# A change to a kernel

A Trainium2 kernel in Tile. Each change is traced through the code before it is run; then its result is given, and at the end why.

## The inputs

From the reference program:

~~~python
D_MODEL = 1024
BATCH = 1
SEQ = 256
DEPTH = 2
CHUNK = 64
Q_BLOCK = 128
NORM_EPS = 1e-6
NEG_INF = -1e30
N_EVEN = (DEPTH + 1) // 2
N_ODD = DEPTH // 2
RWKV_HEAD_DIM = 64
RWKV_WIDTH = D_MODEL // 2
RWKV_HEADS = RWKV_WIDTH // RWKV_HEAD_DIM
DECAY_LORA = 64
ICLR_LORA = 64
GATE_LORA = 160
RWKV_GN_EPS = 1e-5 * RWKV_HEAD_DIM
RWKV_SPLITS = (RWKV_WIDTH, 2 * RWKV_WIDTH, 3 * RWKV_WIDTH,
               3 * RWKV_WIDTH + DECAY_LORA, 3 * RWKV_WIDTH + DECAY_LORA + ICLR_LORA)
RWKV_COLS = 3 * RWKV_WIDTH + DECAY_LORA + ICLR_LORA + GATE_LORA
S5_WIDTH = D_MODEL - RWKV_WIDTH
S5_GROUP = 16
S5_GROUPS = S5_WIDTH // S5_GROUP
S5_STATE = 64
S5_DT_MIN = 1e-3
S5_DT_MAX = 1e-1
IN_COLS = RWKV_COLS + S5_WIDTH
MIX_WIDTH = RWKV_WIDTH + S5_WIDTH
DIFF_HEAD_DIM = 64
DIFF_V_DIM = 2 * DIFF_HEAD_DIM
DIFF_HEADS = D_MODEL // DIFF_V_DIM
DIFF_WIDTH = DIFF_HEADS * DIFF_V_DIM
MEM_LEN = 256
MEM_HEADS = 4
MEM_HEAD_DIM = D_MODEL // MEM_HEADS
D_FF = 2816
N_EXPERTS = 8
TOP_K = 2
~~~

The reference program's inputs, by name, type and shape:

~~~text
x: float32 [1, 256, 1024]
mem: float32 [1, 256, 1024]
norm_mix: float32 [2, 1024]
norm_xattn: float32 [2, 1024]
norm_mem: float32 [2, 1024]
norm_ffn: float32 [2, 1024]
xa_w_q: float32 [2, 1024, 1024]
xa_w_kv: float32 [2, 1024, 2048]
xa_q_gain: float32 [2, 256]
xa_k_gain: float32 [2, 256]
xa_w_o: float32 [2, 1024, 1024]
hy_w_in: float32 [1, 1024, 2336]
rw_mu: float32 [1, 1824]
rw_w0: float32 [1, 512]
rw_w_up: float32 [1, 64, 512]
rw_a0: float32 [1, 512]
rw_a_up: float32 [1, 64, 512]
rw_g_up: float32 [1, 160, 512]
rw_k_k: float32 [1, 512]
rw_k_a: float32 [1, 512]
rw_r_k: float32 [1, 8, 64]
rw_ln_w: float32 [1, 512]
rw_ln_b: float32 [1, 512]
s5_lam_re: float32 [1, 32, 64]
s5_lam_im: float32 [1, 32, 64]
s5_log_dt: float32 [1, 32]
s5_b_re: float32 [1, 32, 64, 16]
s5_b_im: float32 [1, 32, 64, 16]
s5_c_re: float32 [1, 32, 16, 64]
s5_c_im: float32 [1, 32, 16, 64]
s5_d: float32 [1, 512]
s5_w_glu: float32 [1, 512, 512]
s5_b_glu: float32 [1, 512]
hy_w_out: float32 [1, 1024, 1024]
ff_w_gate: float32 [1, 1024, 2816]
ff_w_up: float32 [1, 1024, 2816]
ff_w_down: float32 [1, 2816, 1024]
da_w_qkv: float32 [1, 1024, 3072]
da_q_gain: float32 [1, 64]
da_k_gain: float32 [1, 64]
da_lam_q1: float32 [1, 64]
da_lam_k1: float32 [1, 64]
da_lam_q2: float32 [1, 64]
da_lam_k2: float32 [1, 64]
da_sub_gain: float32 [1, 128]
da_w_o: float32 [1, 1024, 1024]
moe_w_router: float32 [1, 1024, 8]
moe_b_router: float32 [1, 8]
moe_w_gate: float32 [1, 8, 1024, 3584]
moe_w_up: float32 [1, 8, 1024, 3584]
moe_w_down: float32 [1, 8, 3584, 1024]
~~~

## The kernel

This version passes the check below. Parts that the changes do not touch are left out, as marked.

~~~python
import math
from contextlib import ExitStack
import concourse.bass as bass
import concourse.tile as tile
from concourse import mybir
from concourse._compat import with_exitstack
F32 = mybir.dt.float32
F32R = mybir.dt.float32r
I32 = mybir.dt.int32
AF = mybir.ActivationFunctionType
ALU = mybir.AluOpType
AX = mybir.AxisListType
PSUM = bass.MemoryType.PSUM
D = 1024
T = 256
# ... lines 16 to 33 left out
                  ("gm0", 8), ("gm1", 8), ("dgq", 1), ("dgk", 1), ("dsub", 1)):
    COLS[_name] = (_at, _at + _n)
    _at += _n
NCOLS = _at
def _layout(spec):
    d, at = {}, 0
    for name, n in spec:
        d[name] = (at, at + n)
        at += n
# ... lines 43 to 49 stand in the diff
    dbg = dbg or {}
    def pool(name, bufs, **kw):
        return ctx.enter_context(tc.tile_pool(name=name, bufs=bufs, **kw))
    const = pool("const", 1)
    sm = pool("sm", 3)
    W = {}
    def scoped(cx, name, bufs, **kw):
        return cx.enter_context(tc.tile_pool(name=name, bufs=bufs, reuse_waits="tile", **kw))
    def weight_pools(cx, raw, split, per=4):
        W["per"] = per
        W["raw"] = scoped(cx, "rawp", raw)
        W["spl"] = scoped(cx, "wp", split)
    ps_fl = pool("ps_fl", 2, space=PSUM)
    cst = const.tile([128, NCONST], F32, name="cst")
    cols = const.tile([128, NCOLS], F32, name="cols")
# ... lines 65 to 67 left out
    def col(name, i=0):
        lo, hi = COLS[name]
        return cols[:, lo + i:lo + i + 1]
# ... lines 71 to 73 left out
    def bcast_row(ap_row, n):
        return bass.AP(tensor=ap_row.tensor, offset=ap_row.offset, ap=[[0, 128], [1, n]])
    def chunks(src, nk=8, cw=512):
        per = W["per"]
        for r in range(0, nk, per):
            raw = W["raw"].tile([128, per * cw], F32, name="raw", tag="raw")
            nc.sync.dma_start(raw, src[:, r * cw:(r + per) * cw])
            for g in range(0, per, 2):
                wh = W["spl"].tile([128, 2 * cw], F32R, name="wh", tag="wh")
                wl = W["spl"].tile([128, 2 * cw], F32R, name="wl", tag="wl")
                rv = raw[:, g * cw:(g + 2) * cw]
                nc.scalar.activation(wh, rv, AF.Copy)
                nc.vector.tensor_tensor(wl, rv, wh, op=ALU.subtract)
                for j in range(2):
                    yield r + g + j, wh[:, j * cw:(j + 1) * cw], wl[:, j * cw:(j + 1) * cw]
    def mm3(out, lt, r, start, stop, **kw):
        nc.tensor.matmul(out, lhsT=lt[0], rhs=r[0], start=start, stop=False, **kw)
        nc.tensor.matmul(out, lhsT=lt[0], rhs=r[1], start=False, stop=False, **kw)
        nc.tensor.matmul(out, lhsT=lt[1], rhs=r[0], start=False, stop=stop, **kw)
    def mm(out, lt, r, start=True, stop=True, **kw):
        nc.tensor.matmul(out, lhsT=lt, rhs=r, start=start, stop=stop, **kw)
    def rsqrt_small(dst, src, n, scale, eps, sm=sm):
        t = sm.tile([128, n], F32, name="rsq", tag="rsq")
        nc.gpsimd.tensor_scalar(t, src, scale, eps, op0=ALU.mult, op1=ALU.add)
        nc.gpsimd.tensor_tensor(dst, t, mhalf[:, :n], op=ALU.pow)
    def norm(src, gain, jp, inplace=False):
        hn = jp.tile([128, D], F32, name="hn", tag="hn")
        ss = sm.tile([128, 1], F32, name="ss", tag="ss")
        nc.scalar.activation(hn, src, AF.Square, accum_out=ss)
        if inplace:
            hn = src
        rs = sm.tile([128, 1], F32, name="rs", tag="rs")
        rsqrt_small(rs, ss, 1, 1.0 / D, EPS)
        nc.vector.scalar_tensor_tensor(hn, src, rs, gain, op0=ALU.mult, op1=ALU.mult)
        return hn
    def transpose_split(src, dh, dl, c0, b, psp, tag, n=8):
        for g in range(0, n, 4):
            pt = psp.tile([128, 4, 128], F32, name="pt", tag=tag)
            for c in range(4):
                nc.tensor.transpose(pt[:, c], src[:, (g + c) * 128:(g + c + 1) * 128], ident)
            s = slice(c0 + g, c0 + g + 4)
            t = slice(b * 128, (b + 1) * 128)
            nc.scalar.activation(dh[:, s, t], pt, AF.Copy)
            nc.vector.tensor_tensor(dl[:, s, t], pt, dh[:, s, t], op=ALU.subtract)
# ... lines 118 to 120 left out
    def norm_T(i, srcs, xtp, jp, psp, inplace=False):
        g = jp.tile([128, D], F32, name="gain", tag="gain")
        nc.sync.dma_start(g, bcast_row(a["gains"][i:i + 1, :], D))
# ... lines 124 to 127 left out
    def tok_linear(xt, wsrc, evac, ntiles, psp, tag):
        for n in range(ntiles):
            p = [psp.tile([128, 512], F32, name="pm", tag=tag) for b in range(2)]
            for k, wh, wl in chunks(wsrc[n]):
                for b in range(2):
                    t = slice(b * 128, (b + 1) * 128)
                    mm3(p[b], (xt[0][:, k, t], xt[1][:, k, t]), (wh, wl), k == 0, k == 7)
            for b in range(2):
                evac(n, b, p[b])
    f2 = "p a b -> p (a b)"
    def bc(x, n):
        return x[:, None, :].to_broadcast([128, n, x.shape[1]])
    cright = ExitStack()
    fkp = scoped(cright, "fkp", 1, side="right")
    frw = scoped(cright, "frw", 2, side="right")
    fwp = scoped(cright, "fwp", 3, side="right")
# ... lines 144 to 155 stand in the diff
    rp = scoped(ca, "rp", 1)
    cs_ = ExitStack()
    sp = scoped(cs_, "sp", 1)
    x0 = sp.tile([128, 2, D], F32, name="x0")
    for b in range(2):
        nc.sync.dma_start(x0[:, b], a["x"][b * 128:(b + 1) * 128, :])
    nc.sync.dma_start(cst, a["consts"])
    xt = norm_T(0, [x0[:, b] for b in range(2)], rp, sp, ps_tr, True)
    nc.sync.dma_start(cols, a["cols"])
    hcst = hk.tile([128, NHCONST], F32, name="hcst")
    nc.sync.dma_start(hcst, a["hconsts"])
    def H(name):
        lo, hi = HCONST[name]
        return hcst[:, lo:hi]
    def feat_linear(src, groups, cw=512):
        for k, wh, wl in chunks(src, 8, cw):
            for p, m0, width, first in groups:
                mm3(p, (wh[:, m0:m0 + width], wl[:, m0:m0 + width]), (xt[0][:, k], xt[1][:, k]),
                    k == 0 and first, k == 7, skip_group_check=True)
    n16 = [0]
    def p16():
        n16[0] += 1
        return s5.tile([128, 16], F32, name=f"s5c{n16[0]}")
    def c16(name):
        lo, hi = COLS[name]
        return cols[:, lo:hi]
    gts, gstt, gtt = nc.gpsimd.tensor_scalar, nc.vector.scalar_tensor_tensor, nc.gpsimd.tensor_tensor
    rho, fr, fh, fl = [p16() for _ in range(4)]
    halfpi = s5.tile([128, 1], F32, name="halfpi")
    cpad = s5.tile([128, 2, 16, 32], F32, name="cpad")
    sbw = s5.tile([128, 2, 4, 128], F32, name="sbw")
    nc.sync.dma_start(sbw, a["s5_b"])
    def s5_constants():
# ... lines 189 to 206 left out
        gstt(fl, fh, -PI_A, rr, op0=ALU.mult, op1=ALU.add)
        gstt(fl, fh, -(PI_B + PI_C), fl, op0=ALU.mult, op1=ALU.add)
        gts(fl, fl, 1.0 / TWO_PI, None, op0=ALU.mult)
# ... lines 210 to 233 left out
        nc.sync.dma_start(scw, a["s5_c"])
# ... lines 235 to 238 left out
        gtt(x1, scw[:, 0], b16(cr), op=ALU.mult)
        gtt(x2, scw[:, 1], b16(ci), op=ALU.mult)
        for o in (0, 1):
            s = slice(o * 64, o * 64 + 64)
            gtt(cpad[s, 0, :, o * 16:o * 16 + 16], x1[s], x2[s], op=ALU.subtract)
        gtt(x1, scw[:, 0], b16(ci), op=ALU.mult)
        gtt(x2, scw[:, 1], b16(cr), op=ALU.mult)
        for o in (0, 1):
            s = slice(o * 64, o * 64 + 64)
# ... lines 248 to 255 stand in the diff
                wh = fwp.tile([128, 512], F32R, name="fwh", tag="fwh")
                wl = fwp.tile([128, 512], F32R, name="fwl", tag="fwl")
                rv = raw[:, j * 512:(j + 1) * 512]
                if gain is None:
                    nc.scalar.activation(wh, rv, AF.Copy)
                    nc.vector.tensor_tensor(wl, rv, wh, op=ALU.subtract)
                else:
                    g = col(gain, r + j)
                    nc.scalar.activation(wh, rv, AF.Copy, scale=g)
                    nc.vector.scalar_tensor_tensor(wl, rv, g, wh, op0=ALU.mult, op1=ALU.subtract)
                yield r + j, wh, wl
# ... lines 267 to 270 left out
    def memory_norm():
        for b in range(2):
# ... lines 273 to 283 left out
            transpose_split(mem, mth, mtl, 0, b, ps_fl, "fl")
    def memory_kv(l):
# ... lines 286 to 288 left out
        nc.gpsimd.tensor_tensor(gg, cols[:, lo:hi], cols[:, lo2:hi2], op=ALU.mult)
        for n in range(4):
            p = [ps_fl.tile([128, 512], F32, name="pf", tag="fl") for b in range(2)]
            for k, wh, wl in fchunks(a["wkv"][4 * l + n], 8, f"gm{l}"):
                for b in range(2):
                    t = slice(b * 128, (b + 1) * 128)
                    mm3(p[b], (mth[:, k, t], mtl[:, k, t]), (wh, wl), k == 0, k == 7)
            for b in range(2):
# ... lines 297 to 302 left out
                for j in range(2):
                    js = slice(j * 256, j * 256 + 256)
# ... lines 305 to 307 left out
                for j in range(2):
                    js = slice(j * 256, j * 256 + 256)
                    nc.scalar.activation(kx[:, js], p[b][:, js], AF.Copy, scale=rs[:, j:j + 1])
                pt = ps_fl.tile([128, 2, 2, 128], F32, name="ptf", tag="fl")
# ... lines 312 to 317 left out
    def low_priority(fn, by=100000):
        at = tc.cur_priority
# ... lines 320 to 326 left out
    cs_.close()
    zp = scoped(ca, "zp", 2)
    wk = scoped(ca, "wk", 5)
    low_priority(memory_work)
    wlr = rp.tile([128, 512], F32, name="wlr")
    nc.sync.dma_start(wlr[0:64], a["w_up"])
    nc.sync.dma_start(wlr[64:128], a["a_up"])
    gup = rp.tile([128, 2, 512], F32, name="gup")
    nc.sync.dma_start(gup[:, 0], a["g_up"][0:128, :])
    nc.sync.dma_start(gup[0:32, 1], a["g_up"][128:160, :])
    hcol = rk.tile([128, 12], F32, name="hcol")
    w0c = COLS["w0"][0]
    nc.vector.tensor_scalar(hcol[:, 0:8], cols[:, w0c:w0c + 8], 0.5, None, op0=ALU.mult)
    bgc = COLS["b_glu"][0]
    nc.vector.tensor_scalar(hcol[:, 8:12], cols[:, bgc:bgc + 4], 0.5, None, op0=ALU.mult)
# ... lines 342 to 344 left out
    for o in (0, 1):
        s = slice(o * 64, o * 64 + 64)
        nc.gpsimd.tensor_copy(rksel[s, :, o:o + 1], cols[s, rkc:rkc + 4, None])
    uT = s5.tile([128, 4, T], F32, name="uT")
    yb = uT
    def s5_scan():
        iota = C("iota")
        for m in range(4):
            py = ps_s5.tile([128, T], F32, name="py", tag="s5")
            for q in range(4):
                j = 4 * m + q
                rows = slice(32 * q, 32 * q + 32)
                ta = s5w.tile([128, T], F32, name="ta", tag="ta")
                tb_ = s5w.tile([128, T], F32, name="tb", tag="tb")
                sc = s5w.tile([128, 2, T], F32, name="scs", tag="scs")
# ... lines 360 to 363 left out
                gstt(ta, iota, jc(fl), tb_, op0=ALU.mult, op1=ALU.subtract)
# ... lines 365 to 368 left out
                pbu = ps_s5.tile([128, 2, T], F32, name="pbu", tag="s5")
                for ri in range(2):
                    mm(pbu[:, ri], sbw[rows, ri, m], uT[rows, m])
                xc = s5w.tile([128, 2, T], F32, name="xc", tag="xc")
                z = s5w.tile([128, 2, T], F32, name="zz", tag="zz")
# ... lines 374 to 385 left out
                for ri in range(2):
                    mm(py[rows], cpad[:, ri, j], xc[:, ri], ri == 0, ri == 1)
            nc.vector.scalar_tensor_tensor(yb[:, m], uT[:, m], col("s5_d", m), py, op0=ALU.mult, op1=ALU.add)
            t1 = s5w.tile([128, T], F32, name="t1", tag="ta")
# ... lines 390 to 394 left out
    p = [ps_mm.tile([128, 2, T], F32, name="pm", tag="mm") for _ in range(2)]
    feat_linear(a["hy"][3], [(p[m // 2][:, m % 2], m * 128, 128, m % 2 == 0) for m in range(4)])
# ... lines 397 to 399 left out
    zm = rp.tile([128, 3, T + 1], F32, name="zm")
    nc.gpsimd.memset(zm[:, :, 0:1], 0.0)
    p = [ps_mm.tile([128, 512], F32, name="pm", tag="mm") for _ in range(2)]
    feat_linear(a["hy_m"], ((p[0][:, 0:T], 0, 128, True), (p[0][:, T:], 128, 128, False),
# ... lines 404 to 406 left out
    def project(n):
        z = zp.tile([128, 4, T + 1], F32, name="z", tag="z")
        nc.gpsimd.memset(z[:, :, 0:1], 0.0)
        p = [ps_mm.tile([128, 2, T], F32, name="pm", tag="mm") for _ in range(2)]
        feat_linear(a["hy"][n], [(p[m // 2][:, m % 2], m * 128, 128, m % 2 == 0) for m in range(4)])
# ... lines 412 to 422 left out
    zr = rp.tile([128, 3, T], F32, name="zr")
    for i, (mu, width) in enumerate((("mu_wa", 128), ("mu_g0", 128), ("mu_g1", 32))):
# ... lines 425 to 428 left out
    sg = rp.tile([128, 2, T], F32, name="sg")
# ... lines 430 to 433 left out
    for b in range(2):
        tb = slice(b * 128, (b + 1) * 128)
        pg = ps_mm.tile([128, 512], F32, name="pm", tag="mm")
        mm(pg, sg[:, 0, tb], gup[:, 0], True, False)
        mm(pg, sg[0:32, 1, tb], gup[0:32, 1], False, True)
# ... lines 439 to 441 left out
    for br, dst in ((0, lw), (1, av)):
        s = slice(br * 64, br * 64 + 64)
        for m2 in range(2):
            p = ps_mm.tile([128, 2, T], F32, name="pm", tag="mm")
# ... lines 446 to 458 left out
    nc.vector.tensor_tensor_scan(cs.rearrange(f2), rst.rearrange(f2), lw.rearrange(f2), 0.0, op0=ALU.mult, op1=ALU.add)
# ... lines 460 to 473 left out
    for b in range(2):
        for p_ in range(4):
            mm(pk[:, b, 2 * p_:2 * p_ + 2], sq[:, p_, b * 128:(b + 1) * 128], H("sel2"))
    rs = rp.tile([128, 2, 8], F32, name="rs_kk")
    t = sm.tile([128, 2, 8], F32, name="t_kk", tag="t_kk")
    nc.vector.tensor_scalar(t, pk, 1e-24, None, op0=ALU.max)
    nc.gpsimd.tensor_tensor(rs, t, mhalf[:, 0:16].rearrange("p (a b) -> p a b", a=2), op=ALU.pow)
    pr = ps_tr.tile([128, 2, 128], F32, name="pr", tag="tr")
    for b in range(2):
# ... lines 483 to 489 stand in the diff
            mm(p[:, j], sel8[0:8, 2 * m2 + j], rst_)
        s = slice(2 * m2, 2 * m2 + 2)
        nc.vector.tensor_tensor(kk[:, s], kk[:, s], p, op=ALU.mult)
    bt = rk.tile([128, 4, T], F32, name="bt")
    nc.gpsimd.tensor_tensor(bt, av, en, op=ALU.mult)
    nc.vector.tensor_tensor(bt, bt, kk, op=ALU.mult)
    ka = w4("ka")
    for m in range(4):
# ... lines 498 to 515 left out
    def tokmajor(src, name):
        d = rk.tile([128, 2, 512], F32, name=name)
        for b in range(2):
            p = ps_tr.tile([128, 4, 128], F32, name="pt", tag="tr")
            for m in range(4):
                nc.tensor.transpose(p[:, m], src[:, m, b * 128:(b + 1) * 128], ident)
            nc.scalar.activation(d[:, b], p.rearrange(f2), AF.Copy)
        return d
    vtk = tokmajor(v, "vtk")
    ktk = tokmajor(kt, "ktk")
    btk = tokmajor(bt, "btk")
    ca.close()
# ... lines 528 to 544 stand in the diff
    bd32 = H("bd32").rearrange("p (a c) -> p a c", a=4)
    bd64 = H("bd64").rearrange("p (a c) -> p a c", a=2)
    hs = lambda hd: slice(hd * 64, hd * 64 + 64)
    def head_matrices(b, q, xs0, os0):
        tb = slice(b * 128, (b + 1) * 128)
        def ps(*shape):
            return ps_bm.tile([128, *shape], F32, name="pm", tag="bm")
        n2 = u4.tile([128, 4, 2, 128], F32, name="n2", tag="n2")
        arb = u4.tile([128, 4, 128], F32, name="arb", tag="arb")
        a2 = u1.tile([128, 4, 2, 128], F32, name="a2", tag="a2")
        for j in range(4):
            hd = 4 * q + j
            p_, o = hd // 2, (hd % 2) * 64
            s = slice(o, o + 64)
            p = ps(4, 128)
            mm(p[:, 0], ar[s, p_, 0, tb], bt[s, p_, tb])
            mm(p[:, 1], bt[s, p_, tb], ar[s, p_, 1, tb])
            mm(p[:, 2:4], kt[s, p_, tb], ar[s, p_, :, tb])
            nc.vector.tensor_tensor(n2[:, j], p[:, 0:1].to_broadcast([128, 2, 128]), mask_n, op=ALU.mult)
            nc.vector.tensor_tensor(arb[:, j], p[:, 1], mask_a[:, 0], op=ALU.mult)
            nc.vector.tensor_tensor(a2[:, j], p[:, 2:4], mask_a[:, 1:3], op=ALU.mult)
        for i, dst in ((0, xs0), (1, os0)):
            p = ps(256)
            for j in range(4):
                mm(p[:, hs(j)], a2[:, j, i], vtk[:, b, hs(4 * q + j)])
            nc.scalar.activation(dst[:, q * 256:(q + 1) * 256], p, AF.Copy)
        yield
        w, yd = H("eye32")[:, None, :].to_broadcast([128, 4, 32]), None
        for l in range(5):
            p = ps(4, 32)
            for j in range(4):
                mm(p[:, j], n2[:, j, 0], w[:, j])
            qq = u4.tile([128, 4, 32], F32, name="qq", tag="qq")
            nc.vector.tensor_tensor(qq, p, bc(lev[:, l], 4), op=ALU.mult)
            yield
            if l:
                p = ps(4, 32)
                for j in range(4):
                    mm(p[:, j], yd[:, j], qq[:, j])
                nc.vector.tensor_tensor(w, w, p, op=ALU.add)
# ... lines 585 to 593 stand in the diff
            yd = u4.tile([128, 4, 128], F32, name="yd", tag="yd")
            nc.scalar.activation(yd, p, AF.Copy)
            yield
        w64 = u4.tile([128, 4, 2, 32], F32, name="w64", tag="w64")
        nc.vector.tensor_tensor(w64, w[:, :, None, :].to_broadcast([128, 4, 2, 32]),
                                bd64[:, None].to_broadcast([128, 4, 2, 32]), op=ALU.mult)
# ... lines 600 to 608 stand in the diff
        yt = u4.tile([128, 4, 64], F32, name="yt", tag="yt")
        nc.vector.tensor_tensor(yt, w64.rearrange("p a b c -> p a (b c)"), p, op=ALU.add)
        return arb, yt
    def all_matrices():
        xo = [[u2.tile([128, 512], F32, name=n, tag=n) for n in ("xs0", "os0")] for _ in range(2)]
        gens = {(b, q): head_matrices(b, q, *xo[b]) for b in range(2) for q in range(2)}
        res = {}
        while len(res) < 4:
            for k, g in gens.items():
                if k not in res:
                    try:
                        next(g)
                    except StopIteration as e:
# ... lines 622 to 630 stand in the diff
            tcs = slice(step * 64, step * 64 + 64)
            if step:
                px = ps_bm.tile([128, 512], F32, name="pm", tag="bm")
                for p_ in range(4):
                    mm(px[rows, p_ * 128:p_ * 128 + 128], ar[:, p_, 0, tcs], states[step][:, p_])
                nc.vector.tensor_tensor(xs0[rows], xs0[rows], px[rows], op=ALU.add)
            pu = ps_bm.tile([128, 512], F32, name="pm", tag="bm")
            for hd in range(8):
                mm(pu[rows, hs(hd)], yts[hd // 4][rows, hd % 4], xs0[rows, hs(hd)])
            nc.scalar.activation(us[rows], pu[rows], AF.Copy, scale=-1.0)
            if step < 3:
                pS = ps_bm.tile([128, 4, 128], F32, name="pm", tag="bm")
                for p_ in range(4):
                    ps_ = slice(p_ * 128, p_ * 128 + 128)
                    mm(pS[:, p_], ktk[rows, b, ps_], vtk[rows, b, ps_], start=True, stop=False)
                    mm(pS[:, p_], btk[rows, b, ps_], us[rows, ps_], start=False, stop=True)
                sn, so = rs2.tile([128, 4, 128], F32, name="S", tag="S"), states[step]
                states[step + 1] = sn
                for p_ in range(4):
                    dc = ec[:, p_, step, 64:65]
# ... lines 651 to 657 stand in the diff
            step = 2 * b + c
            rows = slice(c * 64, c * 64 + 64)
            if step:
                for p_ in range(4):
                    mm(po[rows, p_ * 128:p_ * 128 + 128], ar[:, p_, 1, step * 64:step * 64 + 64], states[step][:, p_],
                       start=False, stop=True, skip_group_check=True)
        g8 = lambda x: x.rearrange("p (h v) -> p h v", h=8)
        b8 = lambda x: x[:, :, None].to_broadcast([128, 8, 64])
        oc = os0
        nc.vector.tensor_tensor(oc, oc, po, op=ALU.add)
        st = sm.tile([128, 8], F32, name="st", tag="st8")
        nc.vector.tensor_reduce(st, g8(oc), axis=AX.X, op=ALU.add)
        nc.vector.tensor_scalar(st, st, 1.0 / 64, None, op0=ALU.mult)
        nc.vector.tensor_tensor(g8(oc), g8(oc), b8(st), op=ALU.subtract)
        sqo = u1.tile([128, 512], F32, name="sqo", tag="sqo")
        nc.scalar.activation(sqo, oc, AF.Square)
        vs = sm.tile([128, 8], F32, name="vs", tag="st8")
        nc.vector.tensor_reduce(vs, g8(sqo), axis=AX.X, op=ALU.add)
        rso = sm.tile([128, 8], F32, name="rso", tag="st8")
# ... lines 677 to 692 stand in the diff
        nc.vector.scalar_tensor_tensor(gl, yb, 0.5, gh, op0=ALU.mult, op1=ALU.subtract)
        p = [ps_s5.tile([128, 2, T], F32, name="pm", tag="s5") for _ in range(2)]
        for k, wh, wl in fchunks(a["w_glu"], 4):
            for m in range(4):
                ms = slice(m * 128, m * 128 + 128)
                mm3(p[m // 2][:, m % 2], (wh[:, ms], wl[:, ms]), (gh[:, k], gl[:, k]),
                    k == 0 and m % 2 == 0, k == 3, skip_group_check=True)
        for m in range(4):
            t1 = s5w.tile([128, T], F32, name="t1", tag="ta")
# ... lines 702 to 707 left out
        nc.scalar.activation(ymix_h[:, 4:8], yb, AF.Copy)
        nc.vector.tensor_tensor(ymix_l[:, 4:8], yb, ymix_h[:, 4:8], op=ALU.subtract)
    s5_gate()
    cx.close()
    ce = ExitStack()
    hp = ctx.enter_context(tc.tile_pool(name="hp", bufs=1, reuse_waits="tile"))
    h = hp.tile([128, 2, D], F32, name="h")
    for b in range(2):
        nc.sync.dma_start(h[:, b], a["x"][b * 128:(b + 1) * 128, :])
    hb = [h[:, b] for b in range(2)]
    def add_h(n, b, p):
        s = slice(n * 512, (n + 1) * 512)
        nc.vector.tensor_tensor(h[:, b, s], h[:, b, s], p, op=ALU.add)
    ep = lambda name, bufs: scoped(ce, name, bufs)
# ... lines 722 to 729 stand in the diff
    aw = ep("aw", 2)
    def dump(name):
        if name in dbg:
            for b in range(2):
                nc.sync.dma_start(dbg[name][b * 128:(b + 1) * 128, :], h[:, b])
    def cross_attention(l):
        kT = kvp.tile([128, 2, 2, 4, 128], F32, name="kT", tag="kT")
        vm = kvp.tile([128, 2, D], F32, name="vm", tag="vm")
        for i in range(4):
            nc.sync.dma_start(kT[:, i // 2, i % 2].rearrange(f2), kdr[l][i])
# ... lines 740 to 742 left out
        def evac(n, b, p):
            qx = aw.tile([128, 512], F32, name="qx", tag="kx")
            ss = sm.tile([128, 2], F32, name="ssq", tag="ss2")
            for j in range(2):
                js = slice(j * 256, j * 256 + 256)
# ... lines 748 to 778 left out
            po = ps_tr.tile([128, 4, 128], F32, name="pt", tag="tr")
            for j in range(2):
                for e in range(2):
                    c0 = (2 * n + j) * 256 + e * 128
                    for mc in range(2):
                        mm(po[:, 2 * j + e], vm[:, mc, c0:c0 + 128], pT[:, 2 * j + mc], mc == 0, mc == 1)
            s, t = slice(4 * n, 4 * n + 4), slice(b * 128, (b + 1) * 128)
            nc.scalar.activation(ot[0][:, s, t], po, AF.Copy)
            nc.vector.tensor_tensor(ot[1][:, s, t], po, ot[0][:, s, t], op=ALU.subtract)
        tok_linear(xt, a["wq"][2 * l:2 * l + 2], evac, 2, ps_mm, "mm")
        tok_linear(ot, a["wo"][2 * l:2 * l + 2], add_h, 2, ps_mm, "mm")
    def dense_ffn():
        xt = norm_T(6, hb, xtp, jp, ps_tr)
        pd = [[ps_mm.tile([128, 512], F32, name="pm", tag="mm") for _ in range(2)] for _ in range(2)]
        def down(i, hh, hl):
            for c, wh, wl in chunks(a["wdn"][i], 4):
                kk, half = c // 2, c % 2
                for b in range(2):
                    t = slice(b * 128, (b + 1) * 128)
                    mm3(pd[b][half], (hh[:, kk, t], hl[:, kk, t]), (wh, wl), i == 0 and kk == 0, i == 10 and kk == 1)
        prev = None
        for i in range(11):
            p = [ps_tr.tile([128, 2, T], F32, name="pgu", tag="tr"), ps_tr.tile([128, 2, T], F32, name="pgu", tag="tr")]
            for k, wh, wl in chunks(a["wgu"][i]):
                for m in range(2):
                    for gu in range(2):
                        c0 = gu * 256 + m * 128
                        mm3(p[m][:, gu], (wh[:, c0:c0 + 128], wl[:, c0:c0 + 128]), (xt[0][:, k], xt[1][:, k]),
# ... lines 807 to 819 left out
        for b in range(2):
            for n in range(2):
                add_h(n, b, pd[b][n])
    def diff_attention():
# ... lines 824 to 853 left out
        def heads(n, b, p):
# ... lines 855 to 863 left out
            nk = 128 * (b + 1)
            po = ps_mm.tile([128, 4, 128], F32, name="pod", tag="mm")
            hg = 512 // nk
            for j0 in range(0, 4, hg):
                lgs, sus = [], []
                for c in range(2):
                    rows = slice(c * 64, c * 64 + 64)
                    sc = ps_tr.tile([128, hg, nk], F32, name="scd", tag="tr")
                    for j in range(hg):
                        mm(sc[:, j], qT[rows, j0 + j], kT[rows, 4 * n + j0 + j, 0:nk])
                    lg = aw.tile([128, hg, nk], F32, name="lg", tag=f"pr{c}")
                    for j in range(hg):
                        i = 2 * (j0 + j) + c
                        nc.vector.scalar_tensor_tensor(lg[:, j], sc[:, j], rs[:, i:i + 1],
                                                       ali[:, 4 * n + j0 + j, 128 * b:128 * b + nk],
# ... lines 879 to 900 left out
                for j in range(hg):
                    hd = 4 * n + j0 + j
                    for c in range(b + 1):
                        mm(po[:, j0 + j], aT[:, j, c], vd[:, c, hd * 128:(hd + 1) * 128], c == 0, c == b)
            on = aw.tile([128, 4, 128], F32, name="on", tag="kx")
            nc.scalar.activation(on, po, AF.Square)
# ... lines 907 to 910 left out
            nc.vector.tensor_tensor(on, po, r4[:, :, None].to_broadcast([128, 4, 128]), op=ALU.mult)
# ... lines 912 to 914 left out
            s, t = slice(4 * n, 4 * n + 4), slice(b * 128, (b + 1) * 128)
# ... lines 916 to 930 left out
                nc.scalar.activation(kT[:, 4 * n:4 * n + 4, b * 128:(b + 1) * 128], pt, AF.Copy, scale=gg)
        tok_linear(xt, a["wqkv"], evac, 6, ps_mm, "mm")
        tok_linear(ot, a["wdo"], add_h, 2, ps_mm, "mm")
    cross_attention(0)
    dump("h0b")
    dense_ffn()
    dump("h0c")
    cl = ExitStack()
    memp = scoped(cl, "memp", 1)
# ... lines 940 to 946 stand in the diff
    dump("h1b")
    ce.close()
    cm = ExitStack()
    mp = lambda name, bufs: scoped(cm, name, bufs)
    m1 = mp("m1", 1)
    mx2 = mp("mx2", 2)
    g = m1.tile([128, D], F32, name="gain7")
    nc.sync.dma_start(g, bcast_row(a["gains"][7:8, :], D))
    wr = m1.tile([128, 8, 8], F32, name="wr")
    nc.sync.dma_start(wr, a["w_router"])
    br = m1.tile([128, 8], F32, name="br")
    nc.sync.dma_start(br, bcast_row(a["b_router"][0:1, :], 8))
# ... lines 959 to 967 left out
    pf = m1.tile([128, 2, 8, 128], F32R, name="pf")
    gfl = m1.tile([128, 2, 8], F32, name="gfl")
    def route(b):
# ... lines 971 to 973 left out
        lp_ = ps_fl.tile([128, 8], F32, name="lgp", tag="fl")
# ... lines 975 to 1006 left out
        rp_ = ps_fl.tile([128, 8], F32, name="rkp", tag="fl")
# ... lines 1008 to 1011 left out
        for e in range(8):
            (nc.gpsimd if e > 3 else v).tensor_scalar(pf[:, b, e], iota128, rank[:, b, e:e + 1], sel[:, b, e:e + 1],
# ... lines 1014 to 1016 left out
    cp = ps_fl.tile([128, 8], F32, name="cnt", tag="fl")
# ... lines 1018 to 1026 left out
    dk = lambda name, bufs: scoped(ck, name, bufs)
# ... lines 1028 to 1031 left out
    def gather(pr):
        gh = xg.tile([128, 8, 256], F32R, name="gh", tag="gh")
        gl = xg.tile([128, 8, 256], F32R, name="gl", tag="gl")
        for k2 in range(4):
            p = ps_tr.tile([128, 2, 256], F32, name="pgt", tag="tr")
            for j in range(2):
                ks = slice((2 * k2 + j) * 128, (2 * k2 + j + 1) * 128)
                i = 0
                for src in (hnh, hnl):
                    for b in range(2):
                        mm(p[:, j], src[:, b, ks], pf[:, b, 2 * pr:2 * pr + 2].rearrange("p a c -> p (a c)"),
                           i == 0, i == 3)
                        i += 1
            s = slice(2 * k2, 2 * k2 + 2)
# ... lines 1046 to 1048 left out
    def expert(e, gx):
        es = slice((e % 2) * 128, (e % 2 + 1) * 128)
        pt = ps_tr.tile([128, 2, 128], F32, name="ptp", tag="tr")
        for b in range(2):
            nc.tensor.transpose(pt[:, b], pf[:, b, e].bitcast(F32), ident)
# ... lines 1054 to 1056 left out
        for b in range(2):
            mm(pg, pf[:, b, e], gate[:, b, e], b == 0, b == 1)
# ... lines 1059 to 1061 left out
        pd = [ps_fl.tile([128, 512], F32, name="pd", tag="fl") for _ in range(2)]
        def down(s, th, tl):
            for c, wh, wl in chunks(a["md"][7 * e + s]):
                kk, half = c // 2, c % 2
                mm3(pd[half], (th[:, kk], tl[:, kk]), (wh, wl), s == 0 and kk == 0, s == 6 and kk == 3)
        prev = None
        for s in range(7):
            p = [ps_mm.tile([128, 512], F32, name="pgu", tag="mm") for _ in range(2)]
            for i, src in enumerate((a["mg"], a["mu"])):
                for k, wh, wl in chunks(src[7 * e + s]):
                    mm3(p[i], (gx[0][:, k, es], gx[1][:, k, es]), (wh, wl), k == 0, k == 7)
# ... lines 1073 to 1088 left out
        for half in range(2):
            hs = slice(half * 512, half * 512 + 512)
            nc.scalar.activation(yh[:, hs], pd[half], AF.Copy, scale=gs[:, 0:1])
            nc.vector.scalar_tensor_tensor(yl[:, hs], pd[half], gs[:, 0:1], yh[:, hs], op0=ALU.mult, op1=ALU.subtract)
        return pT, yh, yl
    def scatter(pT, yh, yl):
        for half in range(2):
            hs = slice(half * 512, half * 512 + 512)
# ... lines 1097 to 1109 left out
    ck.close()
    flag = nc.values_load(over[0:1, 0:1], skip_runtime_bounds_check_because="a comparison's 0 or 1")
    with tc.If(flag > 0):
        with ExitStack() as co:
            wo_ = co.enter_context(tc.tile_pool(name="ovw", bufs=3))
            o1p = co.enter_context(tc.tile_pool(name="ov1", bufs=1))
            for e in range(N_EXP):
# ... lines 1117 to 1140 left out
                pd = [ps_fl.tile([128, 512], F32, name="pd2", tag="fl") for _ in range(2)]
                for s in range(7):
                    p = [ps_mm.tile([128, 512], F32, name="po4", tag="mm") for _ in range(2)]
                    for i, src in enumerate((a["mg"], a["mu"])):
                        w = wo_.tile([128, 8, 512], F32, name="ow", tag="ow")
                        nc.sync.dma_start(w.rearrange("p a b -> p (a b)"), src[7 * e + s])
# ... lines 1147 to 1158 left out
                    for kk in range(4):
                        for half in range(2):
                            mm(pd[half], ta[:, kk], w[:, kk, half], s == 0 and kk == 0, s == 6 and kk == 3)
                ys = o1p.tile([128, D], F32, name="ys", tag="ys")
                for half in range(2):
                    hs = slice(half * 512, half * 512 + 512)
                    nc.scalar.activation(ys[:, hs], pd[half], AF.Copy, scale=gs)
                    for b in range(2):
                        p = ps_tr.tile([128, 512], F32, name="po6", tag="tr")
                        mm(p, pT[:, b], ys[:, hs])
                        nc.vector.tensor_tensor(h[:, b, hs], h[:, b, hs], p, op=ALU.add)
# ... lines 1170 to 1176 stand in the diff
    import numpy as np
    f = np.float32
    i = np.arange(128)
    r, q = i[:, None], i[None, :]
    def fill(layout, n, parts):
        c = np.zeros((128, n), f)
        for name, v in parts.items():
            lo, hi = layout[name]
            c[:v.shape[0], lo:hi] = v
        return c
    c = fill(CONST, NCONST, {"ident": np.eye(128, dtype=f), "iota": np.tile(np.arange(T, dtype=f), (128, 1)),
                             "tri": (r < q).astype(f)})
    chunk = r // 64 == q // 64
    incl, strict = (chunk & (r <= q)).astype(f), (chunk & (r < q)).astype(f)
    n32 = ((r // 32 == q // 32) & (q < r)).astype(f)
    off = (chunk & (r % 64 >= 32) & (q % 64 < 32)).astype(f)
    lev = []
    t = 32 * (r // 32) + np.arange(32)[None, :]
    for b in (1, 2, 4, 8, 16):
        lev.append(-((t // (2 * b) == r // (2 * b)) & (t // b % 2 == 1) & (r // b % 2 == 0)).astype(f))
    s8 = np.zeros((8, 4, 128), f)
    for p in range(4):
        s8[2 * p, p, :64] = 1
        s8[2 * p + 1, p, 64:] = 1
    hc = fill(HCONST, NHCONST, {
        "mask_n": np.concatenate([n32, off], 1), "mask_a": np.concatenate([incl, strict, incl], 1),
# ... lines 1203 to 1210 stand in the diff
    dist = np.abs(q - k).astype(np.float32)
    slopes = (2.0 ** (-8.0 * np.arange(1, 9) / 8)).astype(np.float32)
    bias = -slopes[:, None, None] * dist
    bias = np.where((k // 64) <= (q // 64), bias, np.float32(-1e30)).astype(np.float32)
    b0 = bias[:, 0:128, 0:128].transpose(1, 0, 2)
    b1 = bias[:, 128:256, :].transpose(1, 0, 2)
    return np.concatenate([b0, b1], 2).reshape(128, 8 * 384)
def _pack(inputs):
    import numpy as np
    I = {k: np.asarray(v) for k, v in inputs.items()}
    f = np.float32
    def tok(w, nb=512):
        K, N = w.shape
        return np.ascontiguousarray(w.reshape(K // 128, 128, N // nb, nb).transpose(2, 1, 0, 3)).reshape(N // nb, 128, -1)
    def c4(v):
        return v.reshape(-1, 128).T
# ... lines 1227 to 1229 left out
    a["gains"] = np.concatenate([I["norm_mix"], I["norm_xattn"], I["norm_mem"], I["norm_ffn"]], 0)
    hy = I["hy_w_in"][0]
    k_, r_, v_, u_ = hy[:, 512:1024], hy[:, 0:512], hy[:, 1024:1536], hy[:, 1824:2336]
    a["hy"] = np.concatenate([tok(w) for w in (k_, r_, v_, u_)], 0)
    a["hy_m"] = tok(np.ascontiguousarray(hy[:, 1536:1824]), 288)[0]
    mu = I["rw_mu"][0]
    cols = np.zeros((128, NCOLS), f)
    def put(name, v):
        lo, hi = COLS[name]
        cols[:v.shape[0], lo:hi] = v
# ... lines 1240 to 1247 left out
    put("r_k", c4(I["rw_r_k"][0].reshape(-1)))
    put("s5_d", c4(I["s5_d"][0]))
    put("b_glu", c4(I["s5_b_glu"][0]))
    put("lam_re", c4(I["s5_lam_re"][0].reshape(-1)))
    put("lam_im", c4(I["s5_lam_im"][0].reshape(-1)))
    put("log_dt", c4(np.repeat(I["s5_log_dt"][0], 64)))
    for l in range(2):
        put(f"gq{l}", c4(I["xa_q_gain"][l]))
        put(f"gk{l}", c4(I["xa_k_gain"][l]))
        put(f"gm{l}", c4(I["norm_mem"][l]))
    put("dgq", np.tile(I["da_q_gain"][0], 2)[:, None])
# ... lines 1259 to 1265 stand in the diff
    a["ln"] = np.stack([I["rw_ln_w"][0], I["rw_ln_b"][0]])
    sb = np.zeros((2, 4, 4, 2, 16, 2, 64), f)
    for ri, n in enumerate(("s5_b_re", "s5_b_im")):
        bm = I[n][0].reshape(4, 4, 2, 64, 16)
        for g in range(2):
            sb[ri, :, :, g, :, g, :] = bm[:, :, g].transpose(0, 1, 3, 2)
    a["s5_b"] = sb.reshape(2, 4, 128, 128).transpose(2, 0, 1, 3)
    a["s5_c"] = np.stack([I[n][0].reshape(16, 2, 16, 64).transpose(1, 3, 0, 2).reshape(128, 16, 16)
                          for n in ("s5_c_re", "s5_c_im")], 1)
    a["w_glu"] = tok(I["s5_w_glu"][0])[0]
    a["hy_out"] = tok(I["hy_w_out"][0])
    cat = lambda ws, nb=512: np.concatenate([tok(w, nb) for w in ws], 0)
    a["wkv"], a["wq"], a["wo"] = cat(I["xa_w_kv"]), cat(I["xa_w_q"]), cat(I["xa_w_o"])
    gt, ut = (I[n][0].reshape(8, 128, 11, 256).transpose(2, 1, 0, 3) for n in ("ff_w_gate", "ff_w_up"))
    a["wgu"] = np.concatenate([gt, ut], 3).reshape(11, 128, 4096)
    a["wdn"] = I["ff_w_down"][0].reshape(11, 2, 128, D).transpose(0, 2, 1, 3).reshape(11, 128, 2 * D)
# ... lines 1282 to 1284 left out
    a["lam"] = np.stack([I["da_lam_" + n][0] for n in ("q1", "k1", "q2", "k2")])
    a["alibi"] = _alibi()
    a["w_router"] = I["moe_w_router"][0].reshape(8, 128, 8).transpose(1, 0, 2)
    a["b_router"] = I["moe_b_router"]
    for n, m in (("mg", "gate"), ("mu", "up")):
        a[n] = I["moe_w_" + m][0].reshape(8, 8, 128, 7, 512).transpose(0, 3, 2, 1, 4).reshape(56, 128, 4096)
    a["md"] = I["moe_w_down"][0].reshape(8, 7, 4, 128, D).transpose(0, 1, 3, 2, 4).reshape(56, 128, 4096)
    return {k: np.ascontiguousarray(a[k]) for k in _INS}
def kernel(**inputs):
    import numpy as np
# ... lines 1295 to 1303 left out
    return np.asarray(r.results[0]["out"]).reshape(1, T, D)
~~~

## The check

Each version is built for the chip and then run in the instruction-level simulator with its race detector on. The run must end, and the outputs must be finite and agree with the reference within bounds. A version can fail by a data race, a semaphore race, a deadlock, NaN or inf, wrong values, a read of memory that it has not written, or a refusal by the build. The simulator fills memory that was never written with NaN and refuses most reads of bytes that still belong to an earlier tile. Tile gives a tile its slot at its first write; tiles of one tag take their slots in the order in which the code first writes them, while other ready work may be reordered; a deadlock over slots is found when the kernel is built.

## Change 1, to the kernel above

~~~diff
--- before.py
+++ after.py
@@ -43,7 +43,7 @@
     return d, at
 CONST, NCONST = _layout((("ident", 128), ("iota", 256), ("tri", 128)))
 HCONST, NHCONST = _layout((("mask_n", 256), ("mask_a", 384), ("lev", 160), ("bd32", 128), ("bd64", 64),
-                           ("eye32", 32), ("bd", 128), ("sel2", 2), ("sel8", 512)))
+                           ("eye32", 32), ("bd", 128), ("sel2", 2)))
 @with_exitstack
 def kernel_body(ctx: ExitStack, tc: tile.TileContext, a: dict, out: bass.AP, dbg=None):
     nc = tc.nc
@@ -144,12 +144,12 @@
     fs2 = scoped(cright, "fs2", 2, side="right")
     smf = scoped(cright, "smf", 2, side="right")
     cx = ExitStack()
+    s5w = scoped(cx, "s5w", 2)
+    s5 = scoped(cx, "s5", 1)
     hk = scoped(cx, "hk", 1)
     rk = scoped(cx, "rk", 1)
-    s5 = scoped(cx, "s5", 1)
     ca = ExitStack()
     ps_s5 = scoped(cx, "ps_s5", 2, space=PSUM)
-    s5w = scoped(cx, "s5w", 2)
     ps_mm = scoped(ca, "ps_mm", 2, space=PSUM)
     ps_tr = scoped(ca, "ps_tr", 2, space=PSUM)
     weight_pools(ca, 4, 2, 2)
@@ -248,8 +248,8 @@
             nc.vector.scalar_tensor_tensor(cpad[s, 1, :, o * 16:o * 16 + 16], x1[s], -1.0, x2[s],
                                            op0=ALU.mult, op1=ALU.subtract)
     s5_constants()
-    def fchunks(src, nk=8, gain=None):
-        for r in range(0, nk, 2):
+    def fchunks(src, nk=8, gain=None, order=None):
+        for r in order or range(0, nk, 2):
             raw = frw.tile([128, 1024], F32, name="fraw", tag="fraw")
             nc.sync.dma_start(raw, src[:, r * 512:(r + 2) * 512])
             for j in range(2):
@@ -483,7 +483,8 @@
         nc.tensor.transpose(pr[:8, b], rs[:, b], ident)
     rst_ = rp.tile([8, T], F32, name="rst_")
     nc.scalar.activation(rst_, pr[:8].rearrange(f2), AF.Copy)
-    sel8 = H("sel8").rearrange("p (a b) -> p a b", a=4)
+    sel8 = rp.tile([8, 4, 128], F32, name="sel8")
+    nc.sync.dma_start(sel8.rearrange(f2), a["sel8"])
     for m2 in range(2):
         p = ps_mm.tile([128, 2, T], F32, name="pm", tag="mm")
         for j in range(2):
@@ -528,17 +529,12 @@
     cym = ExitStack()
     ymp = scoped(cym, "ymp", 1, side="right")
     ymix_h, ymix_l = new_xt(ymp)
-    ps_bm = scoped(cx, "ps_bm", 4, space=PSUM)
-    un = scoped(cx, "un", 2)
+    ps_bm = scoped(cx, "ps_bm", 3, space=PSUM)
+    ps_po = scoped(cx, "ps_po", 1, space=PSUM)
     u2 = scoped(cx, "u2", 2)
     rs2 = scoped(cx, "rs2", 2)
-    rb = scoped(cx, "rb", 1)
     u4 = scoped(cx, "u4", 4)
     u1 = scoped(cx, "u1", 1)
-    lnw = rb.tile([128, 512], F32, name="lnw")
-    nc.sync.dma_start(lnw, bcast_row(a["ln"][0:1, :], 512))
-    lnb = rb.tile([128, 512], F32, name="lnb")
-    nc.sync.dma_start(lnb, bcast_row(a["ln"][1:2, :], 512))
     lev = H("lev").rearrange("p (l c) -> p l c", l=5)
     mask_n = H("mask_n").rearrange("p (a c) -> p a c", a=2)
     mask_a = H("mask_a").rearrange("p (a c) -> p a c", a=3)
@@ -585,9 +581,10 @@
             else:
                 w0_, w = w, u4.tile([128, 4, 32], F32, name="w2", tag="w2")
                 nc.vector.tensor_tensor(w, w0_, qq, op=ALU.add)
-            wd = un.tile([128, 4, 4, 32], F32, name="wd", tag="wd")
+            wd = u4.tile([128, 4, 4, 32], F32, name="wd", tag="wd")
             nc.vector.tensor_tensor(wd, w[:, :, None, :].to_broadcast([128, 4, 4, 32]),
                                     bd32[:, None].to_broadcast([128, 4, 4, 32]), op=ALU.mult)
+            yield
             p = ps(4, 128)
             for j in range(4):
                 nc.tensor.transpose(p[:, j], wd[:, j].rearrange(f2), ident)
@@ -600,9 +597,8 @@
         p = ps(4, 64)
         for j in range(4):
             mm(p[:, j], n2[:, j, 1], w64[:, j].rearrange(f2))
-        q64 = u1.tile([128, 4, 64], F32, name="q64", tag="q64")
+        q64 = u1.tile([128, 4, 64], F32, name="q64", tag="sqo")
         nc.scalar.activation(q64, p, AF.Copy, scale=-1.0)
-        yield
         p = ps(4, 64)
         for j in range(4):
             mm(p[:, j], yd[:, j], q64[:, j])
@@ -622,9 +618,8 @@
                         res[k] = e.value
         return [([res[b, q][0] for q in range(2)], [res[b, q][1] for q in range(2)], *xo[b]) for b in range(2)]
     states = [None] * 4
-    def block_recurrence(b, arbs, yts, xs0, os0):
-        tb = slice(b * 128, (b + 1) * 128)
-        us = u1.tile([128, 512], F32, name="us", tag="us")
+    def block_states(b, arbs, yts, xs0, os0):
+        us = u2.tile([128, 512], F32, name="us", tag="us")
         for c in range(2):
             step = 2 * b + c
             rows = slice(c * 64, c * 64 + 64)
@@ -651,7 +646,10 @@
                     nc.vector.scalar_tensor_tensor(sn[:, p_], pS[:, p_], dc, H("bd"), op0=ALU.mult, op1=ALU.mult)
                     if step:
                         nc.vector.scalar_tensor_tensor(sn[:, p_], so[:, p_], dc, sn[:, p_], op0=ALU.mult, op1=ALU.add)
-        po = ps_bm.tile([128, 512], F32, name="pm", tag="bm")
+        return us
+    def block_output(b, arbs, os0, us, ln):
+        tb = slice(b * 128, (b + 1) * 128)
+        po = ps_po.tile([128, 512], F32, name="po", tag="po")
         for hd in range(8):
             mm(po[:, hs(hd)], arbs[hd // 4][:, hd % 4], us[:, hs(hd)], start=hd == 0, stop=False, skip_group_check=True)
         for c in range(2):
@@ -677,16 +675,21 @@
         rsqrt_small(rso, vs, 8, 1.0 / 64, GN_EPS)
         bv = u1.tile([128, 512], F32, name="bv", tag="bv")
         nc.gpsimd.tensor_tensor(g8(bv), g8(vtk[:, b]), b8(bon[:, b]), op=ALU.mult)
-        nc.gpsimd.tensor_tensor(bv, bv, lnb, op=ALU.add)
+        nc.gpsimd.tensor_tensor(bv, bv, ln[:, 1], op=ALU.add)
         nc.vector.tensor_tensor(g8(oc), g8(oc), b8(rso), op=ALU.mult)
-        nc.vector.tensor_tensor(oc, oc, lnw, op=ALU.mult)
+        nc.vector.tensor_tensor(oc, oc, ln[:, 0], op=ALU.mult)
         nc.vector.tensor_tensor(oc, oc, bv, op=ALU.add)
         nc.vector.tensor_tensor(oc, oc, gt[:, b], op=ALU.mult)
         if "ya" in dbg:
             nc.sync.dma_start(dbg["ya"][tb, :], oc)
-        transpose_split(oc, ymix_h, ymix_l, 0, b, ps_bm, "bm", n=4)
-    for b, m in enumerate(all_matrices()):
-        block_recurrence(b, *m)
+        transpose_split(oc, ymix_h, ymix_l, 0, b, ps_po, "po", n=4)
+    mats = all_matrices()
+    ln = u1.tile([128, 2, 512], F32, name="ln", tag="a2")
+    for i in range(2):
+        nc.sync.dma_start(ln[:, i], bcast_row(a["ln"][i:i + 1, :], 512))
+    us = [block_states(b, *mats[b]) for b in range(2)]
+    for b in range(2):
+        block_output(b, mats[b][0], mats[b][3], us[b], ln)
     def s5_gate():
         gh, gl = ymix_h[:, 4:8], ymix_l[:, 4:8]
         nc.scalar.activation(gh, yb, AF.Copy, scale=0.5)
@@ -722,8 +725,19 @@
     ps_mm = pool("ps_mm2", 4, space=PSUM)
     ps_tr = pool("ps_tr2", 2, space=PSUM)
     weight_pools(ce, 3, 3)
-    tok_linear((ymix_h, ymix_l), a["hy_out"], add_h, 2, ps_mm, "mm")
+    py = [[(ps_mm if n else ps_fl).tile([128, 512], F32, name="pf", tag="mm" if n else "fl") for b in range(2)]
+          for n in range(2)]
+    for half in (1, 0):
+        for n in range(2):
+            for k, wh, wl in fchunks(a["hy_out"][n], order=range(4 * half, 4 * half + 4, 2)):
+                for b in range(2):
+                    t = slice(b * 128, (b + 1) * 128)
+                    mm3(py[n][b], (ymix_h[:, k, t], ymix_l[:, k, t]), (wh, wl), k == 4, k == 3)
+    for b in range(2):
+        for n in range(2):
+            add_h(n, b, py[n][b])
     cym.close()
+    cright.close()
     xtp = ep("xtp", 2)
     kvp = ep("kvp", 1)
     jp = ep("jp", 1)
@@ -940,7 +954,6 @@
     diff_attention()
     dump("h1a")
     cl.close()
-    cright.close()
     ck = ExitStack()
     raw_moe = ck.enter_context(tc.tile_pool(name="rawm", bufs=5, reuse_waits="tile", side="right"))
     cross_attention(1)
@@ -1170,7 +1183,7 @@
             for b in range(2):
                 nc.sync.dma_start(out[b * 128:(b + 1) * 128, :], h[:, b])
     cm.close()
-_INS = ["x", "gains", "cols", "consts", "hconsts", "hy_m", "hy", "w_up", "a_up", "g_up", "ln", "s5_b", "s5_c", "w_glu", "hy_out",
+_INS = ["x", "gains", "cols", "consts", "hconsts", "sel8", "hy_m", "hy", "w_up", "a_up", "g_up", "ln", "s5_b", "s5_c", "w_glu", "hy_out",
         "mem", "wkv", "wq", "wo", "wgu", "wdn", "lam", "alibi", "wqkv", "wdo",
         "w_router", "b_router", "mg", "mu", "md"]
 def _constants():
@@ -1203,8 +1216,8 @@
         "lev": np.concatenate(lev, 1), "bd32": (r // 32 == q // 32).astype(f),
         "bd64": (r // 32 % 2 == np.arange(64)[None, :] // 32).astype(f),
         "eye32": (r % 32 == np.arange(32)[None, :]).astype(f), "bd": chunk.astype(f),
-        "sel2": np.stack([i < 64, i >= 64], 1).astype(f), "sel8": s8.reshape(8, 512)})
-    return c, hc
+        "sel2": np.stack([i < 64, i >= 64], 1).astype(f)})
+    return c, hc, s8.reshape(8, 512)
 def _alibi():
     import numpy as np
     q, k = np.arange(T)[:, None], np.arange(T)[None, :]
@@ -1259,7 +1272,7 @@
     put("dgk", np.tile(I["da_k_gain"][0], 2)[:, None])
     put("dsub", I["da_sub_gain"][0][:, None])
     a["cols"] = cols
-    a["consts"], a["hconsts"] = _constants()
+    a["consts"], a["hconsts"], a["sel8"] = _constants()
     a["w_up"] = I["rw_w_up"][0]
     a["a_up"] = I["rw_a_up"][0]
     a["g_up"] = I["rw_g_up"][0]
~~~

### Trace

1. The hunks in order.
- `HCONST`: `sel8` dropped (512 columns).
- Pools: `s5w` and `s5` now open before `hk` and `rk`.
- `fchunks`: new `order` argument.
- `sel8`: an `rp` tile [8,4,128] loaded from `a["sel8"]`.
- `ps_bm` 4 to 3, new `ps_po` 1; `un`, `rb`, `lnw`, `lnb` removed.
- `wd` moved to `u4`, with a yield after it.
- `q64` takes tag `sqo`; the yield after it is removed.
- `block_recurrence` split into `block_states` and `block_output`; `us` in `u2`; `ln` in `u1` tag `a2`.
- `hy_out` goes through `fchunks` with `py` in `ps_fl` and `ps_mm`; `cright.close()` moves up to here.
- Host: `_INS`, `_constants` and `_pack` carry `sel8`.

2. Who writes `sel8`? `nc.sync.dma_start(sel8.rearrange(f2), a["sel8"])` moves 8 x 512 into 8 x (4*128). `_constants` returns three values and `_pack` unpacks three; `s8.reshape(8, 512)` keeps the order (p, column). The return of `_pack` filters by `_INS`, which now has the name. The operand `sel8[0:8, 2 * m2 + j]` is [8,128] against `rst_` [8,256], both starting at partition 0. `fill` no longer names `sel8`, so `layout[name]` has no missing key. The declaration of DRAM inputs is in lines left out. Closed on the printed lines.

3. Space while `cx` lives, in bytes per partition. Removed: `un` 2*2048, `lnw` and `lnb` 4096, `q64` 1024, `us` 2048 in `u1`, `hcst` 2048; total 13312. Added: `wd` 4*2048 = 8192, `us` 2*2048 = 4096; total 12288. `ln` is 2*512*4 = 4096, equal to `a2` at 4*2*128*4. `q64` (1024) fits under `sqo` (2048). The phase shrinks by 1 KiB. In the `ca` phase `sel8` costs 2048 in `rp` and frees 2048 in `hcst`. Level.

4. PSUM banks. With `cx`: `ps_fl` 2, `ps_s5` 2, `ps_bm` 3, `ps_po` 1 = 8. With `ce`: `ps_fl` 2, `ps_mm2` 4, `ps_tr2` 2 = 8. The Trainium skill's PSUM page gives eight 2 KiB banks, and every tile here is at most 2 KiB. Fits exactly.

5. Can three `bm` slots deadlock the four interleaved generators? Per segment between yields: the first makes four `p` (one per j), each read by the three vector ops, then two read by copies. Level 0: `p` into `qq`, yield. Next segment for l > 0: `p` into `w`, then `wd`, yield. Then `p` transposed and copied to `yd`, yield. Tail: `p` into `q64`, `p` into `yt`, return. Every `bm` tile is read out in the segment that makes it, so none waits for a later generator turn. With the old yield after `q64`, a single-slot `q64` would have left three `p` tiles held by generators 2 to 4 while generator 1 needs another; the yield is gone, so that cycle cannot form.

6. `wd` now crosses a yield. Round: generators 1 to 4 each write one `wd`, four slots full. Next turn generator 1 transposes its own. Its level l+1 `wd` is coded two turns later, after that read. The last level is alike. `wd` is computed from `w` before the yield, and `w` is next changed only after the following `qq`. `yd` and `qq` also have four slots, one live per generator. Closed.

7. Shared tags. `a2` is written by four generators in their first segments, each read by its own matmuls there; `ln` comes after `mats = all_matrices()`, is loaded in both halves and is the last `a2` tile, so nothing waits behind it. `q64` tiles, four, then `sqo` for b = 0 and 1: `q64` is read by `mm(p[:, j], yd[:, j], q64[:, j])` in the same segment. Closed.

8. `us` and the states. `us` has two slots for b = 0 and 1; both row halves, 0:64 and 64:128, are written by the copy from `pu` for c = 0 and 1, so the 128-row read in `block_output` finds all of it written. Tag `S` has two slots and three tiles: step 0 makes `states[1]`, step 1 `states[2]`, step 2 `states[3]`. Does `states[3]` wait for something behind it? It needs the slot of `states[1]`, whose last reader is now `mm(po[rows, ...], ar[:, p_, 1, ...], states[step][:, p_], ...)` in `block_output(0)`, written in the code after `block_states(1)`. Formerly that read came first.

9. Is that a cycle? The read needs `po`, `us[0]`, `arbs` of b = 0 and `states[1]`. `us[0]` is finished in steps 0 and 1. `po` comes from `ps_po`, tag `po`, and is the first tile of that tag, so it waits for no `bm` tile. Nothing it needs depends on `states[3]`. The step 2 `pS` holds one `bm` slot; the step 3 `px` depends on `states[3]`, so it is not ready and does not stand in front of `po`. Ready work may be scheduled ahead, so `po`'s matmuls run, `states[1]` is released, `states[3]` is written, and step 3 goes on. Had `po` stayed in tag `bm`, it would have been ordered behind the step 3 `px`, and a cycle would exist; the separate pool breaks it. It rests on the scheduler passing a blocked instruction, which the stated rule allows.

10. `ps_po` with one slot: `po`(0) is read by the add into `oc`; then `pt`(0) is read by two split ops; then `po`(1), `pt`(1). Each is consumed before the next. `po`'s group starts with `start=hd == 0`, the others without, and the state matmuls follow with `start=False`: unchanged and, in one bank, consistent with the Trainium skill's PSUM page, since only one start clears it.

11. Names in the split functions. `block_states` uses `tcs`, `rows`, `states`, `ktk`, `btk`, `ec`; `tb` is not read there. `block_output` defines `tb`, `step` and `rows`. `mats[b]` is (arbs, yts, xs0, os0), so indices 0 and 3 are right.

12. `hy_out`. `order=range(4 * half, 4 * half + 4, 2)`: half 1 gives r = 4, 6 so k = 4, 5, 6, 7; half 0 gives r = 0, 2 so k = 0 to 3. Both ranges are truthy. Each of four banks gets start at k = 4 (first matmul) and stop at k = 3 (last). No other start touches those banks between. Sum over all eight k. The `raw` slice reaches column 8*512 = 4096, the width of `tok` output. `add_h(n, b, ...)` matches `py[n][b]`.

13. Slots there: `py[0]` takes both `fl` slots. Earlier `fl` tiles belong to the memory work, coded earlier with low priority, so they are written first and depend on memory inputs, constants and the `f*` pools, none on `py`. No `fl` tile is coded between the first and last write of `py[0]` in the printed lines. The tags `fraw`, `fwh`, `fwl` are also in code order: memory work, `s5_gate`, `hy_out`. No back edge.

14. `cright.close()` now follows `cym.close()`. `cym` opened later on the right side, so the order is last-in first-out. The printed users of `fchunks` are all before it; `cross_attention` reads `kdr` through `kvp`. The later `rawm` pool on the right still opens after the close. Space can only fall. Tiles that reuse the region wait on old tiles, none of which needs a later one.

15. Pool reorder: `h` may now overlay `s5w` or `s5`, released after `s5_gate`; `s5_gate` reads nothing of `h`, so it is only a wait.

16. Weighing: no certain fault. The riskiest new access is the `states[1]` read in `block_output(0)` against the two-slot tag `S`; it closes by `po = ps_po.tile(...)`, which is independent of the blocked `bm` tiles. Remaining risk is scheduler behaviour at that point and the left-out lines. The forecast is a pass.

Verdict before the run: it passes the check (chance of passing: 85 in 100).

### Result

The version passed the check.

## Why change 1 passed

A near version deadlocked:

~~~text
DeadlockException: Deadlock detected!
Tile bv_3373 (needed by I-3374, InstTensorTensor from kernel.py::678) is waiting for a slot of tag 'bv' (without tag= or offset=, a tile's tag is its name) of pool 'u1' (bufs=1); all of that tag's slots are held by bv_3329.
Tile q64_3142 (needed by I-3143, InstActivation from kernel.py::601) is waiting for a slot of tag 'sqo' of pool 'u1' (bufs=1); all of that tag's slots are held by q64_3133.
Tile pm_3162 (needed by I-3163, InstMatmult from kernel.py::94) is waiting for a slot of tag 'bm' of pool 'ps_bm' (bufs=3); all of that tag's slots are held by pm_3137, pm_3146, pm_3155.
[cut]
~~~

From that version to this one:

~~~diff
--- before.py
+++ after.py
@@ -600,5 +600,4 @@
         q64 = u1.tile([128, 4, 64], F32, name="q64", tag="sqo")
         nc.scalar.activation(q64, p, AF.Copy, scale=-1.0)
-        yield
         p = ps(4, 64)
         for j in range(4):
~~~

The riskiest place is the tail of `head_matrices`, where `q64` has one slot in `u1` and `ps_bm` now has three. The kernel before this change had the same single-slot `q64` and the same `yield` after it. Its fourth `ps_bm` slot protected it: three products could wait while the first generator still got its own.

The near version keeps that `yield` with three slots. The first generator writes `q64_3133` and yields. The other three each fill a product, `pm_3137`, `pm_3146` and `pm_3155`. Each product is released only by a copy into `q64`, and `q64_3142` waits for `q64_3133`. That tile is released by the matmuls into `pm_3162`, which waits for a `bm` slot, so the cycle closes. The `bv_3373` wait is likely downstream.

Without the `yield`, `q64` is written and read by `mm(p[:, j], yd[:, j], q64[:, j])` in one turn. The second product is therefore coded before the next generator's first. The deciding rule, that tiles of one tag get their slots in code order, comes from the stated build rules; the message shows the held slots. Separately, `po = ps_po.tile(...)` keeps the late read of `states[1]` from queuing behind the step 3 `px`. A variant without that pool was not run.

On a chip. No chip run of this version is shown, and a pass in the simulator leaves that open.

The trace in hindsight. The forecast was right. Step 5 decided it: it named the exact cycle, "three `p` tiles held by generators 2 to 4 while generator 1 needs another", and the near version's message shows it. Step 16 ranked the `states[1]` read as riskiest; steps 8 and 9 closed that by the `ps_po` pool, and the pass settles the doubt about the scheduler there, though not the counterfactual. Step 2 left the DRAM declaration of `sel8` to omitted lines, and the pass settles it. Step 15's "may now overlay" was a guess about placement that did not matter.

To carry over. When a change cuts the slots of a tag shared by interleaved generators, count, at each `yield`, the tiles still held when a single-slot tile crosses it, and check that the generator which must release that tile can still get a slot.
